# A change to a kernel

A Trainium2 kernel in Tile. Each change is traced through the code before it is run; then its result is given, and at the end why.

## The inputs

From the reference program:

~~~python
D_MODEL = 2048
BATCH = 1
SEQ = 1024
DEPTH = 1
DEC_BATCH = 1
DEC_SEQ = 256
PAST_LEN = 128
HEAD_DIM = 128
N_HEADS_A = 8
N_KV_A = 2
N_HEADS_B = 8
D_A = N_HEADS_A * HEAD_DIM
D_KV_A = N_KV_A * HEAD_DIM
D_B = N_HEADS_B * HEAD_DIM
D_MIX = D_A + D_B
D_IN = D_A + 2 * D_KV_A + D_A + 4 * D_B
N_META = 16
GRID_W = 64
WIN_R_MAX = 8
WIN_C = 16
Q_BLOCK = 128
ROPE_THETA = 10000.0
EPS = 1e-6
kernel_name = "hymba_gqa_natten_encoder"
_drawn_inputs = setup_inputs
def setup_inputs(seed: int = 0) -> dict:
    key = jax.random.key(seed)
    ks = jax.random.split(key, 12)
    f32 = jnp.float32
    return {
        "x_prompt": jax.random.normal(ks[0], (BATCH, SEQ, D_MODEL), f32),
        "x_sample": jax.random.normal(ks[1], (DEC_BATCH, DEC_SEQ, D_MODEL), f32),
        "meta_tokens": jax.random.normal(ks[2], (N_META, D_MODEL), f32),
        "norm_w": 1.0 + 0.02 * jax.random.normal(ks[3], (DEPTH, D_MODEL), f32),
        "w_in": jax.random.normal(ks[4], (DEPTH, D_MODEL, D_IN), f32) * D_MODEL ** -0.5,
        "q_norm_a": 1.0 + 0.02 * jax.random.normal(ks[5], (DEPTH, HEAD_DIM), f32),
        "k_norm_a": 1.0 + 0.02 * jax.random.normal(ks[6], (DEPTH, HEAD_DIM), f32),
        "q_norm_b": 1.0 + 0.02 * jax.random.normal(ks[7], (DEPTH, HEAD_DIM), f32),
        "k_norm_b": 1.0 + 0.02 * jax.random.normal(ks[8], (DEPTH, HEAD_DIM), f32),
        "rpb": 0.1 * jax.random.normal(ks[9], (DEPTH, N_HEADS_B, 2 * WIN_R_MAX - 1, 2 * WIN_C - 1), f32),
        "w_out": jax.random.normal(ks[10], (DEPTH, D_MIX, D_MODEL), f32) * D_MIX ** -0.5,
    }
def setup_inputs(seed=0):
    import zlib
    import numpy as np
    out = dict(_drawn_inputs(seed))
    spreads = {}
    factors = {'norm_w': 8.0,
     'q_norm_a': 8.0,
     'k_norm_a': 8.0,
     'q_norm_b': 8.0,
     'k_norm_b': 8.0,
     'rpb': 8.0}
    for name, (base, spread) in spreads.items():
        noise = np.random.default_rng([zlib.crc32(name.encode()), seed]).standard_normal(out[name].shape)
        drawn = base * np.exp(spread * noise) if base else spread * noise
        out[name] = __import__('jax').numpy.asarray(drawn.astype(out[name].dtype))
    for name, factor in factors.items():
        out[name] = (out[name] * factor).astype(out[name].dtype)
    return out
~~~

## The kernel

This version passes the check below. Parts that the changes do not touch are left out, as marked.

~~~python
# ... lines 1 to 4 stand in the diff
import concourse.bass_isa as bass_isa
import concourse.tile as tile
from concourse import mybir
from concourse.bass_utils import run_bass_kernel_spmd
from concourse.masks import make_identity
F32 = mybir.dt.float32
F32R = mybir.dt.float32r
BF16 = mybir.dt.bfloat16
AF = mybir.ActivationFunctionType
ALU = mybir.AluOpType
RED = bass_isa.ReduceOp
PSUM = bass.MemoryType.PSUM
DRAM = bass.MemoryType.DRAM
P = 128
DM = 2048
KT = 16
NMETA = 16
M3 = 3 * NMETA
ML = 4 * NMETA
NS = 256
NP = 1024
# ... lines 26 to 31 left out
ALIGN = 128
NH = 8
EPS = 1e-6
SCALE = 128 ** -0.5
NEG = -1e30
QB = 256
# ... lines 38 to 44 left out
WCH = 4
LAG = 6
TH = (NP + NS) // 2
NT = TH // P
FB = 512
FH = DM // 2
QA, KA, VA, ZA, QB_, KB, VB, ZB = 0, 8, 10, 12, 20, 28, 36, 44
AGAIN = {KA, VA, ZA} | {a + h for a in (QB_, KB, VB, ZB) for h in range(4, 8)}
class Kern:
    def __init__(self, tc, io):
        self.tc, self.nc, self.io = tc, tc.nc, io
    def split(self, hi, lo, full):
        nc = self.nc
        self.hi = nc.scalar.copy(hi, full).ins
        return nc.vector.tensor_tensor(out=lo, in0=full, in1=hi.bitcast(F32), op=ALU.subtract).ins
# ... lines 60 to 72 left out
    def load_x(self, kt):
        if kt < KT and kt not in self.xraw:
            r = self.xr.tile([P, T1], F32, tag="xr", name="xr")
            self.nc.sync.dma_start(r[:], self.io["x1"][:, kt, :])
            self.xraw[kt] = r[:]
    def square(self, kt):
        nc, r = self.nc, self.xraw[kt]
        if kt == 0:
# ... lines 81 to 84 left out
    def get_x(self, kt):
        nc = self.nc
        if kt not in self.xs:
            for i in range(kt, kt + 3):
                self.load_x(i)
            r = self.xraw[kt]
            t = self.x.tile([P, 2, T1], F32R, tag="x", name="x", align_bytes=ALIGN)
            h, l = t[:, 0, :], t[:, 1, :]
            w = self.nw[:, kt:kt + 1]
            nc.scalar.activation(h, r, AF.Copy, scale=w)
            nc.vector.scalar_tensor_tensor(out=l, in0=r, scalar=w, in1=h.bitcast(F32), op0=ALU.mult, op1=ALU.subtract)
            if kt >= LAG:
                self.square(kt - LAG)
            self.xs[kt] = [(h, l)]
            if kt == KT - 1:
# ... lines 100 to 102 left out
                for i in range(KT - LAG, KT):
                    self.square(i)
                self.token_scale(*self.scale, T1)
        return self.xs[kt]
    def load_x2(self, kt):
        nc, n = self.nc, T2 // 2
        nc.sync.dma_start(self.x2d[kt][:], self.io["x2"][:, kt, :])
        out = []
        for i in range(2):
            r = self.xr.tile([P, T1], F32, tag="xr", name="xq")
            nc.sync.dma_start(r[:, :n], self.io["x2"][:, kt, n * i:n * i + n])
            out.append(r[:, :n])
        return out
    def square_x2(self, kt, rs):
        nc, n = self.nc, T2 // 2
        rb = self.scale2[0]
        for i, r in enumerate(rs):
            c = rb[:, n * i:n * i + n]
            with self.tc.issue_after(self.lasthi):
                nc.scalar.activation(c if kt == 0 else r, r, AF.Square, scale=DM ** -0.5)
            if kt:
                with self.tc.issue_after(self.lastsplit):
                    nc.vector.tensor_tensor(out=c, in0=c, in1=r, op=ALU.add)
# ... lines 126 to 132 stand in the diff
            ta = self.x.tile([P, 2, NB], F32R, tag="xa", name="x", align_bytes=ALIGN)
            tb = self.xb.tile([P, NX], F32R, tag="xb", name="xb", align_bytes=ALIGN)
            o = 0
# ... lines 136 to 147 stand in the diff
        nc = self.nc
        nc.gpsimd.partition_all_reduce(eb[:], rb[:], P, RED.add)
        nc.vector.tensor_scalar(out=eb[:], in0=eb[:], scalar1=EPS, scalar2=None, op0=ALU.add)
        for o in range(0, T, 392):
            n = min(392, T - o)
            rr = self.rsqrt(eb[:, o:o + n], n)
            nc.scalar.mul(rb[:, o:o + n], rr[:], -1.0)
        nc.vector.tensor_scalar(out=eb[:], in0=eb[:], scalar1=EPS, scalar2=None, op0=ALU.mult)
    def strips(self, jobs, getx):
        nc, tc = self.nc, self.tc
# ... lines 158 to 167 stand in the diff
                        self.lastw = nc.sync.dma_start(w[:, i:e], self.io["w_in"][s][:, c * WCH + i:c * WCH + e, :]).ins
                    wh = wp.tile([P, WCH, P], F32R, tag="wh", name="wh")
                    wl = wp.tile([P, WCH, P], F32R, tag="wl", name="wl")
                    if self.second and s not in AGAIN:
                        nc.sync.dma_start(wl[:].bitcast(F32), self.wld[s][:, c * WCH:(c + 1) * WCH, :])
                        nc.scalar.copy(wh[:], w[:])
                    else:
                        for i, e in cuts:
                            self.lastsplit = self.split(wh[:, i:e], wl[:, i:e], w[:, i:e])
                            self.lasthi = self.hi
# ... lines 178 to 184 stand in the diff
                    first, last = kt == 0, kt == KT - 1
                    for (wh, wl), ps, (_, blocks, _) in zip(ws, out, jobs):
                        p, n = ps[b], blocks[b][1]
# ... lines 188 to 197 stand in the diff
        self.place += 1
    def put(self, n, f, *a):
        self.due.setdefault(self.place + n, []).append((f, *a))
    def qk_evac(self, ps, o, n, wc, rope, segs, full=None):
        nc = self.nc
        ms = self.ev.tile([P, n], F32, tag="ev", name="ms")
        nc.scalar.activation(ms[:], ps[:, :n], AF.Square, scale=P ** -0.5)
        m2 = self.ev.tile([P, n], F32, tag="ev", name="m2")
        nc.gpsimd.partition_all_reduce(m2[:], ms[:], P, RED.add)
        nc.vector.tensor_tensor(out=m2[:], in0=m2[:], in1=self.eb[:, o:o + n], op=ALU.add)
        if rope is not None:
            t = self.ev.tile([P, n], F32, tag="ev", name="t")
            nc.scalar.activation(t[:], ps[:, :n], AF.Copy, scale=wc)
            ts = self.ev.tile([P, n], F32, tag="ev", name="ts")
# ... lines 212 to 218 left out
        if rope is not None:
            nc.vector.tensor_tensor(out=r[:], in0=t[:], in1=r[:], op=ALU.mult)
        else:
            d = r[:] if full is None else full
            nc.vector.scalar_tensor_tensor(out=d, in0=ps[:, :n], scalar=wc, in1=r[:], op0=ALU.mult, op1=ALU.mult)
        for a, m, hi, lo in segs:
            if lo is None:
                nc.sync.dma_start(hi, r[:, a:a + m])
            else:
                self.split(hi, lo, r[:, a:a + m])
    def v_rows(self, ps, o, n):
        vt = self.ev.tile([P, n], F32, tag="ev", name="vt")
        self.nc.vector.tensor_tensor(out=vt[:], in0=ps[:, :n], in1=self.rb[:, o:o + n], op=ALU.mult)
        return vt
# ... lines 233 to 239 stand in the diff
        z = self.ev.tile([P, n], F32, tag="ev", name="z")
        nc.vector.tensor_tensor(out=z[:], in0=ps[:, :n], in1=self.rb[:, o:o + n], op=ALU.mult)
        a = self.ev.tile([P, n], F32, tag="ev", name="za")
        nc.scalar.activation(a[:], z[:], AF.Abs)
        nc.scalar.activation(a[:], a[:], AF.Exp, scale=-1.0)
        nc.scalar.activation(a[:], a[:], AF.Ln, bias=1.0)
        nc.vector.scalar_tensor_tensor(out=a[:], in0=z[:], scalar=0.0, in1=a[:], op0=ALU.min, op1=ALU.subtract)
        nc.scalar.activation(a[:], a[:], AF.Exp)
        for c, m, dst in segs:
            nc.vector.tensor_tensor(out=dst, in0=z[:, c:c + m], in1=a[:, c:c + m], op=ALU.mult)
    def meta_scores(self, pm, meta, qh, ql, scale):
# ... lines 251 to 257 stand in the diff
    def all_max(self, m1, sm):
        nc = self.nc
        nc.vector.tensor_tensor(out=m1[:NMETA], in0=m1[:NMETA], in1=sm[:NMETA], op=ALU.max)
        ma = self.t.tile([P, QB], F32, tag="t", name="ma")
        nc.gpsimd.partition_all_reduce(ma[:], m1[:], P, RED.max)
        return ma
    def meta_probs(self, sm, ma, es):
        nc = self.nc
        nc.vector.tensor_tensor(out=sm[:], in0=sm[:], in1=ma[:M3], op=ALU.subtract)
        nc.scalar.activation(sm[:], sm[:], AF.Exp, scale=es)
        pm3 = self.pms[self.npm % 2]
        self.npm += 1
        nc.scalar.copy(pm3[:M3], sm[:])
        nc.vector.tensor_tensor(out=pm3[32:M3], in0=sm[32:M3], in1=pm3[32:M3].bitcast(F32), op=ALU.subtract)
        return pm3
    def all_sum(self, a1, sm, tot=None):
        nc = self.nc
        nc.vector.tensor_tensor(out=a1[:NMETA], in0=a1[:NMETA], in1=sm[:NMETA], op=ALU.add)
        if tot is None:
            tot = self.t.tile([P, QB], F32, tag="t", name="tot")
        nc.gpsimd.partition_all_reduce(tot[:], a1[:], P, RED.add)
        return tot
    def put_y(self, po, tot, zs, ydst):
        nc = self.nc
        r = self.t.tile([P, QB], F32, tag="t", name="r")
        nc.scalar.activation(r[:], tot[:], AF.Ln)
        nc.scalar.activation(r[:], r[:], AF.Exp, scale=-1.0)
        nc.vector.tensor_tensor(out=tot[:], in0=tot[:], in1=r[:], op=ALU.mult)
        nc.vector.scalar_tensor_tensor(out=r[:], in0=tot[:], scalar=2.0, in1=r[:], op0=ALU.subtract, op1=ALU.mult)
        y = self.y.tile([P, QB], F32, tag="y", name="y")
        if len(zs.shape) == 3:
            nc.vector.tensor_tensor(out=y[:].rearrange("p (g r) -> p g r", g=4), in0=po[:].rearrange("p (g r) -> p g r", g=4),
                                    in1=zs, op=ALU.mult)
# ... lines 291 to 297 stand in the diff
        qh, ql = q[:, 0, :], q[:, 1, :]
        S = []
        mx = None
        for p in range(nt // 2):
            ps = self.sp.tile([P, 2, QB], F32, tag="sp", name="sp")
            for i in range(2):
                kh, kl = keys[2 * p + i]
                nc.tensor.matmul(ps[:, i, :], kh, qh, start=True, stop=False)
                nc.tensor.matmul(ps[:, i, :], kh, ql, start=False, stop=False)
                nc.tensor.matmul(ps[:, i, :], kl, qh, start=False, stop=True)
            s = self.s.tile([P, 2, QB], F32, tag="S", name="S")
            nc.scalar.copy(s[:], ps[:])
            S.append(s)
            if p == 1:
                mx = self.mx.tile([P, 2, QB], F32, tag="mx", name="mx")
                nc.vector.tensor_tensor(out=mx[:], in0=S[0][:], in1=ps[:], op=ALU.max)
            elif p > 1:
                nc.vector.tensor_tensor(out=mx[:], in0=mx[:], in1=ps[:], op=ALU.max)
        pm = self.sp.tile([P, 2, QB], F32, tag="sp", name="sm_ps")
        sm = self.meta_scores(pm[:, 0, :], meta, qh, ql, 1.0)
        src = S[0] if mx is None else mx
        m1 = self.t.tile([P, QB], F32, tag="t", name="m1")
        nc.vector.tensor_tensor(out=m1[:], in0=src[:, 0, :], in1=src[:, 1, :], op=ALU.max)
        ma = self.all_max(m1, sm)
        mb = ma[:].unsqueeze(1).to_broadcast([P, 2, QB])
        for p in range(nt // 2):
# ... lines 324 to 326 left out
            if p == 1:
                acc = self.mx.tile([P, 2, QB], F32, tag="mx", name="acc")
# ... lines 329 to 331 left out
        pm3 = self.meta_probs(sm, ma, SCALE)
        src = S[0] if nt == 2 else acc
        a1 = self.t.tile([P, QB], F32, tag="t", name="a1")
        nc.vector.tensor_tensor(out=a1[:], in0=src[:, 0, :], in1=src[:, 1, :], op=ALU.add)
        tot = self.all_sum(a1, sm)
        yield
        po = self.op.tile([P, QB], F32, tag="po", name="po")
        for j in range(nt):
            p, i = divmod(j, 2)
            if i == 0:
                ph = self.ph.tile([P, 2, QB], F32R, tag="ph", name="ph", align_bytes=ALIGN)
                pl = self.ph.tile([P, 2, QB], F32R, tag="pl", name="pl", align_bytes=ALIGN)
                self.split(ph[:], pl[:], S[p][:])
            vh, vl = vals[j]
            nc.tensor.matmul(po[:], vh, ph[:, i, :], start=j == 0, stop=False)
            nc.tensor.matmul(po[:], vl, ph[:, i, :], start=False, stop=False)
            nc.tensor.matmul(po[:], vh, pl[:, i, :], start=False, stop=False)
        nc.tensor.matmul(po[:], vmeta, pm3[:], start=False, stop=True)
        self.put_y(po, tot, zs, ydst)
    def attend_sample(self, q, zs, k, km, vals, vmeta, tab, ydst):
        nc = self.nc
        ps = self.sp.tile([P, 2, QB], F32, tag="sp", name="sp")
# ... lines 354 to 356 left out
        pm = self.sp.tile([P, 2, QB], F32, tag="sp", name="sm_ps")
        nc.tensor.matmul(pm[:M3, 0, :], km, q, start=True, stop=True)
        sm = self.sm.tile([M3, QB], F32, tag="Sm", name="Sm")
        nc.scalar.activation(sm[:], pm[:M3, 0, :], AF.Copy, scale=SCALE)
        s = self.s.tile([P, 2, QB], F32, tag="S", name="S")
        s = s[:].rearrange("p a b -> p (a b)")
        w = 2 * HALF
        nc.vector.scalar_tensor_tensor(out=s[:, :w], in0=ps[:, :w], scalar=SCALE, in1=tab, op0=ALU.mult, op1=ALU.add)
        def ap(t, off, dims):
            return bass.AP(t.tensor, t.offset + off, [list(t.ap[0])] + dims)
        def gather(name, op):
            m = self.t.tile([P, QB], F32, tag="t", name=name)
# ... lines 369 to 371 left out
        ma = self.all_max(gather("m1", ALU.max), sm)
# ... lines 373 to 375 left out
        pm3 = self.meta_probs(sm, ma, 1.0)
        tot = self.all_sum(gather("a1", ALU.add), sm)
        yield
        po = self.op.tile([P, QB], F32, tag="po", name="po")
# ... lines 380 to 382 left out
        self.put_y(po, tot, zs, ydst)
    def attend_strip(self, q, qf, zs, k, meta, vals, vmeta, tab, w, ydst):
        nc = self.nc
        qv = q[:].rearrange("p i (g r) -> p i g r", g=4)[:, :, :, 64 * w:64 * w + 64]
        qfv = qf[:].rearrange("p (g r) -> p g r", g=4)[:, :, 64 * w:64 * w + 64]
        groups = {0: (0, 2), 3: (2, 4), 1: (0, 3), 2: (1, 4)}
        pa = self.sp.tile([P, 2, QB], F32, tag="sp", name="sp")
        pb = self.sp.tile([P, 2, QB], F32, tag="sp", name="sp")
        sa = self.s.tile([P, 2, QB], F32, tag="S", name="S")
        sb = self.s.tile([P, 2, QB], F32, tag="S", name="S")
# ... lines 393 to 395 left out
        for t in (0, 3, 1, 2):
# ... lines 397 to 400 left out
            if t == 3:
                sm = self.meta_scores(pa[:, 256:], meta, qv[:, 0], qv[:, 1], SCALE)
        ty = WTYPE[w]
        for x, y, n, o in ((sa, pa, 256, 64), (sb, pb, 384, 0)):
            nc.vector.scalar_tensor_tensor(out=x[:, :n], in0=y[:, :n], scalar=SCALE, in1=tab[:, ty, o:o + n],
                                           op0=ALU.mult, op1=ALU.add)
        def ap(t, off, dims):
            return bass.AP(t.tensor, t.offset + off, [list(t.ap[0])] + dims)
        def gather(name, op):
            m = self.t.tile([P, QB], F32, tag="t", name=name)
# ... lines 411 to 415 left out
        ma = self.all_max(gather("m1", ALU.max), sm)
# ... lines 417 to 421 left out
        pm3 = self.meta_probs(sm, ma, 1.0)
        tot = self.mx.tile([P, 2, QB], F32, tag="mx", name="tot")[:, 0, :]
        self.all_sum(gather("a1", ALU.add), sm, tot)
        yield
        po = self.op.tile([P, QB], F32, tag="po", name="po")
        nc.tensor.matmul(po[:], vmeta, pm3[:], start=True, stop=False)
        for t in (0, 3, 1, 2):
            a, e = groups[t]
            nc.tensor.matmul(po[:, 64 * a:64 * e], vals[:, t, :], part(sa, sb, t), start=False, stop=t == 2)
        self.put_y(po, tot, zs, ydst)
    def bias_table(self, h, name, shape):
        tab = self.tab.tile([P, *shape], F32, tag="bt", name=name)
        with self.tc.issue_after(self.lastw):
            self.nc.sync.dma_start(tab[:], self.io[name][h])
        return tab
    def rows_out(self, vt, n, dst, o):
        nc = self.nc
        for a in range(0, n, 4 * P):
            offs = range(a, min(n, a + 4 * P), P)
            full = [x for x in offs if x + P <= n]
            t = self.ev.tile([P, 4, P], F32, tag="ev", name="vl")
# ... lines 443 to 449 stand in the diff
            if f < len(offs):
                m = n - offs[f]
                t = self.ev.tile([m, P], F32, tag="ev", name="vl")
                nc.scalar.copy(t[:], tp[:m, f, :])
                nc.sync.dma_start(dst[o + n - m:o + n], t[:])
    def copy_km(self, k):
        km = self.k.tile([P, 8, NMETA], F32R, tag="km", name="km")[:, :7]
        for i, c, n in ((0, 0, 4), (1, 4, 3)):
            self.nc.scalar.copy(km[:, c:c + n], k[:, i, :].bitcast(F32).unsqueeze(1).to_broadcast([P, n, NMETA]))
        return km.rearrange("p c m -> p (c m)")
    def load_vm(self, g):
        vm3 = self.vm3s[g % len(self.vm3s)]
        self.nc.sync.dma_start(vm3[:M3].bitcast(F32), self.vmd[g][:])
        return vm3
    def meta_tiles(self):
        self.npm = 0
        self.pms = [self.mt.tile([P, QB], F32R, tag=f"Pm{i}", name="Pm") for i in range(2)]
        self.vm3s = [self.mt.tile([P, P], F32R, tag="vm", name="vm3")]
        for t in (*self.pms, *self.vm3s):
            self.nc.gpsimd.memset(t[:].bitcast(F32), 0.0)
# ... lines 470 to 477 stand in the diff
            if 0 <= kt < KT:
                with self.tc.issue_after(self.lastw):
                    self.xsq[kt] = self.load_x2(kt)
            if self.projected == 48:
                self.early = self.lastw
        jobs = [(p[0], p[1], [p[3] if len(p) > 3 else (self.pp, "pp")] * len(p[1])) for p in parts]
        out = self.strips(jobs, self.xs.__getitem__ if self.second else self.get_x)
        return [p[2](ps) for p, ps in zip(parts, out)]
    def w_sums(self):
        nc, w = self.nc, self.io["w_out"]
        def sub(out, a, b):
            nc.vector.tensor_tensor(out=out, in0=a, in1=b, op=ALU.subtract)
        for k in range(8):
            for o in range(0, FH, FB):
                q = {}
                for n, j, c in (("12", k, FH + o), ("11", k, o), ("22", 8 + k, FH + o), ("21", 8 + k, o)):
                    r = self.xr.tile([P, FB], F32, tag="xr", name="wq")
                    nc.sync.dma_start(r[:], w[:, j, c:c + FB])
                    q[n] = r[:]
                yield
                with self.tc.issue_after(self.lastsplit):
                    sub(q["11"], q["12"], q["11"])
                    sub(q["12"], q["22"], q["12"])
                    sub(q["22"], q["22"], q["11"])
                    sub(q["21"], q["22"], q["21"])
                for n, p in (("11", 5), ("12", 7), ("22", 6), ("21", 4)):
                    nc.sync.dma_start(self.td[p][:, k, o:o + FB], q[n])
# ... lines 505 to 511 stand in the diff
        self.start_chunk(T1)
        vm3s = self.vm3s
        self.vm3s = vm3s + [self.v.tile([P, P], F32R, tag="vmz", name="vm3")]
        nc.gpsimd.memset(self.vm3s[1][:].bitcast(F32), 0.0)
        nc.sync.dma_start(self.nw[:], io["norm_w"])
        self.load_x(0)
        wz = self.ev.tile([P, 2 * QB], BF16, tag="ev", name="wz")
        nc.vector.memset(wz[:], 0.0)
        warm = self.sp.tile([P, 2, QB], F32, tag="sp", name="warm")
        for _ in range(WARM):
            nc.tensor.matmul(warm[:].rearrange("p a b -> p (a b)"), wz[:, :P], wz[:], start=True, stop=True)
        rope = self.tab.tile([P, 2, T1], F32, tag="bt", name="rope")
        ct, st = rope[:, 0, :], rope[:, 1, :]
        B0, BQ = (0, T1), (0, NS + C1P)
        PM = NS + C1P
        def kb_strip(s, g, wc):
            kf = self.k.tile([P, T1], F32, tag="k1", name="kcf")
# ... lines 529 to 535 left out
        def qb_strip(s, h, wc):
            q = self.s.tile([P, 2, QB], F32, tag="S", name="qs")
# ... lines 538 to 545 left out
            kt_ = self.k.tile([P, 2, T1], F32R, tag="k1", name="kc1")
# ... lines 547 to 551 left out
        def v_strip(s, g):
            loc = g > 1
            vs = self.v.tile([P, 2 if loc else 4, P], F32 if loc else F32R, tag="v0", name="vs")
            vm = self.v.tile([NMETA, 2, P], F32R, tag="vm1", name="vm")
            def evac(ps):
                vt = self.v_rows(ps[0], *B0)
                self.split(vm[:, 0:1, :], vm[:, 1:2, :], self.v_turn(vt, [PM], NMETA))
                if loc:
                    nc.scalar.copy(vs[:], self.v_turn(vt, [0, P]))
                else:
                    self.split(vs[:, :2, :], vs[:, 2:, :], self.v_turn(vt, [0, P]))
                self.rows_out(vt[:, NS:PM], C1P, self.vn[g], 0)
                for i, j in enumerate((0, 1, 0)):
                    nc.sync.dma_start(self.vmd[g][NMETA * i:NMETA * (i + 1)], vm[:, j, :].bitcast(F32))
                return vs, self.load_vm(g)
            return s, [B0], evac
        def q_strip(s, h, wc, rope):
            q = self.s.tile([P, 2, QB], F32R, tag="S", name="qs")
            def evac(ps):
                o, n = BQ
                qp = [self.ev.tile([P, C1P], F32R, tag="ev", name="qp") for _ in range(2)]
# ... lines 573 to 578 left out
        def z_strip(s, h):
            z = self.zlater = self.mx.tile([P, QB], F32, tag="mx", name="zs")
            def evac(ps):
                zp = self.ev.tile([P, C1P], F32, tag="ev", name="zp")
                self.z_evac(ps[0], *BQ, [(0, NS, z[:]), (NS, C1P, zp[:])])
                nc.sync.dma_start(self.zd[h][:, :C1P], zp[:])
                return z
            return s, [BQ], evac
        def run(h, q, z, k, v, vm, tab):
            k, km = k
            ydst = self.yd[h // 8][:, NP // P:, h % 8, :]
            if tab is not None:
                return self.attend_sample(q, z[:], k, km, v, vm[:], tab, ydst)
            keys = [(k[:, 0, P * j:P * j + P], k[:, 1, P * j:P * j + P]) for j in range(2)]
            return self.attend(q, z[:], keys, km, [(v[:, j, :], v[:, 2 + j, :]) for j in range(2)], vm[:], ydst)
        def later(h, args):
            def parts():
                yield from run(h, *args())
            g = parts()
            for n in PARTS:
                self.put(n, next, g, None)
        pr = self.project
        kw, qw, kwb, qwb = (self.nqkw[:, i:i + 1] for i in (1, 0, 3, 2))
        for g in range(2):
            if g == 0:
                self.consts = [(self.qkw[:], io["qkw"]), (ct, io["ropec"][:, :T1]), (st, io["ropes"][:, :T1])]
                k, (v, vm), z = pr(k_strip(KA, 0, kw, True), v_strip(VA, 0), z_strip(ZA, 0))
                self.woff = 300
            else:
                k, = pr(k_strip(KA + g, g, kw, True))
                (v, vm), = pr(v_strip(VA + g, g))
            for h in range(4 * g, 4 * g + 4):
                if h:
                    z, = pr(z_strip(ZA + h, h))
                q, = pr(q_strip(QA + h, h, qw, True))
                later(h, lambda a=(q, z, k, v, vm, None): a)
# ... lines 615 to 622 stand in the diff
                got["z"] = self.zlater
                got["tab"] = self.bias_table(h, "bs", (2 * HALF,))[:]
# ... lines 625 to 632 stand in the diff
        nc, io = self.nc, self.io
        self.vm3s = self.vm3s[:1]
        self.second = True
        self.xs = {}
        self.rb, self.eb = self.scale2
        rope = self.tab.tile([P, 2, T2], F32, tag="bt", name="rope2")
        ct, st = rope[:, 0, :], rope[:, 1, :]
        self.consts = [(ct, io["ropec"][:, T1:]), (st, io["ropes"][:, T1:])]
        self.load_all_x()
        BL = [(0, NB), (NB, T2 - NB)]
        def k_first(g):
            t = self.k.tile([P, 2 * NP + 2 * NMETA], F32R, tag="k1", name="kf", align_bytes=ALIGN)
            k, m = (x.rearrange("p (i n) -> p i n", i=2) for x in (t[:, :2 * NP], t[:, 2 * NP:]))
            nc.sync.dma_start(k[:, :, :C1P].bitcast(F32), self.kd[g][:, :, :C1P])
            nc.sync.dma_start(m.bitcast(F32), self.kd[g][:, :, C1P:])
# ... lines 648 to 667 left out
        def v_windows(h):
            v = []
            for i in range(2):
                t = self.v.tile([P, 8, P], F32, tag=f"v{i}", name="vw", align_bytes=ALIGN)
                for j in range(2):
                    o = 32 * WIN0[2 * i + j]
                    nc.sync.dma_start(t[:, 4 * j:4 * j + 4, :], self.vn[2 + h][:].rearrange("(t p) d -> p t d", t=4)[o:o + P])
                    v.append(t[:, 4 * j:4 * j + 4, :])
# ... lines 676 to 685 left out
        def z_strip(s, h):
            z = self.z.tile([P, NP], F32, tag="z", name="z")
            nc.sync.dma_start(z[:, :C1P], self.zd[h][:, :C1P])
            def evac(ps):
                for p, (o, n) in zip(ps, BL):
                    self.z_evac(p, o, n, [(0, n, z[:, C1P + o:C1P + o + n])])
                return z
            return s, BL, evac
# ... lines 694 to 706 left out
            k = self.k.tile([P, NP + NMETA], F32, tag="k1", name="kfull", align_bytes=ALIGN)
# ... lines 708 to 715 left out
        def q_load(h):
            qf = self.qf.tile([P, NP], F32, tag="qf", name="qfull")
            nc.sync.dma_start(qf[:, :C1P], self.qfd[h][:])
            nc.sync.dma_start(qf[:, C1P:], self.q2d[h][:])
            q = self.q.tile([P, 2, NP], F32R, tag="q", name="q", align_bytes=ALIGN)
            self.split(q[:, 0, :], q[:, 1, :], qf[:])
            return q, qf
# ... lines 723 to 728 left out
        def run(h, q, z, k, v):
            (k, km), (v, vm) = k, v
            for b in range(4):
                c = slice(QB * b, QB * b + QB)
                keys = [(k[:, 0, o:o + P], k[:, 1, o:o + P]) for o in range(0, NP, P)]
                for _ in self.attend(q[:, :, c], z[:, c], keys, km, v, vm[:], self.yd[0][:, 2 * b:2 * b + 2, h, :]):
                    pass
        kq, vz, blocks = {}, {}, {}
        def load_kq(h):
            kq[h] = k_load(2 + h), self.bias_table(h, "bt", (3, 384)), q_load(8 + h)
        def load_vz(h):
            vz[h] = v_windows(h), z_load(8 + h)
        def scores(h, b):
            (k, km), tab, (q, qf) = kq[h]
            (v, vm), z = vz[h]
            blocks[h, b] = self.attend_strip(q, qf, strips_of(z[:])[:, :, 64 * b:64 * b + 64], k, km, v[b], vm[:], tab, b,
                                             self.yd[1][:, b // 2:NP // P:2, h, 64 * (b % 2):64 * (b % 2) + 64])
# ... lines 746 to 751 stand in the diff
                o = 4 + 6 * h
                for b in range(4):
                    todo += [(o + b, 2, scores, h, b), (o + b + 2, 0, values, h, b)]
                if h + 2 < NH:
                    todo += [(max(o + 3, 8 * h - 2), 3, load_kq, h + 1), (max(o + 5, 8 * h), 1, load_vz, h + 1)]
            todo.append((LATE - 2, 3, load_kq, NH - 1))
            for n, _, f, *a in sorted(todo, key=lambda x: x[:2]):
                self.put(n, f, *a)
        pr = self.project
        kw, qw, kwb, qwb = (self.nqkw[:, i:i + 1] for i in (1, 0, 3, 2))
        late = []
        for h in range(NH):
            late += [v_rows_of(VB + h, 2 + h), qk_late(KB + h, kwb, self.k2d[2 + h]), qk_late(QB_ + h, qwb, self.q2d[8 + h]),
                     z_late(ZB + h, self.zd[8 + h])]
        def fill(n):
            for _ in range(min(n, len(late))):
                pr(late.pop(0))
        for g in range(2):
            if g == 0:
                k, _ = pr(k_strip(KA, 0, kw, True), v_rows_of(VA, 0))
            else:
                k, = pr(k_strip(KA + g, g, kw, True))
                pr(v_rows_of(VA + g, g))
            v = v_tiles(g)
            for h in range(4 * g, 4 * g + 4):
                z, = pr(z_strip(ZA + h, h) + (((self.sp, "sp"),) if h == 0 else ()))
                q, = pr(q_strip(QA + h, h, qw, True))
                run(h, q, z, k, v)
                fill(FILL)
# ... lines 781 to 787 stand in the diff
                if 0 <= b < 4:
                    self.put(n, f, NH - 1, b)
    def in_order(self, traced):
        cur = self.nc.cur_bb.bb.instructions
        last = {}
        for n, i in enumerate(cur):
            if n >= traced and i.engine in last:
                self.tc.add_manual_dep(i, last[i.engine], mybir.DependencyInfo(
                    mybir.DependencyClass.NoSync, mybir.DependencyReason.DATA), reason="in_order")
            last[i.engine] = i.name
        return len(cur)
    def y_load(self, p, t):
        def half(i, h):
            r = self.yr.tile([P, 8, P], F32, tag="yr", name="yr")
            self.nc.sync.dma_start(r[:], self.yd[i][:, NT * h + t])
            return r[:]
        if p in (1, 2):
            los = [self.w.tile([P, WCH, P], F32R, tag="wl", name="yl") for _ in range(2)]
            for i, l in enumerate(los):
                self.lasty = self.nc.sync.dma_start(l[:].bitcast(F32), self.yd[p - 1][:, t, WCH * i:WCH * i + WCH]).ins
            return los
        return [half(*x) for x in {7: [(0, 0), (0, 1)], 5: [(0, 1), (1, 1)], 6: [(0, 0)], 3: [(1, 0)], 4: [(1, 1)]}[p]]
    def y_operand(self, p, t, r):
        nc = self.nc
        if p in (1, 2):
            his, los, full = [], r, [l[:].bitcast(F32) for l in r]
            for l, f in zip(los, full):
                his.append(self.w.tile([P, WCH, P], F32R, tag="wh", name="yh"))
# ... lines 816 to 827 left out
        for i in range(2):
            his.append(self.w.tile([P, WCH, P], F32R, tag="wh", name="yh"))
            los.append(self.w.tile([P, WCH, P], F32R, tag="wl", name="yl"))
            self.split(his[i][:], los[i][:], v[:, WCH * i:WCH * i + WCH])
# ... lines 832 to 835 left out
        r = self.xb.tile([P, FB], F32, tag="xb", name="ww", align_bytes=ALIGN)[:]
# ... lines 837 to 845 left out
    def x_load(self, p, t, b):
# ... lines 847 to 850 left out
        self.nc.sync.dma_start(o[:], self.io["xr"][:, NT * h + t, FH * c + FB * b:][:, :FB])
        return o
    def products(self, ws, y):
        nc = self.nc
        ps = self.pq.tile([P, FB], F32, tag="pq", name="pq")
        for k in range(8):
            wh, wl = ws[k][:, 0, :], ws[k][:, 1, :]
            yh, yl = (a[k // WCH][:, k % WCH, :] for a in y)
            nc.tensor.matmul(ps[:], yh, wh, start=k == 0, stop=False)
            nc.tensor.matmul(ps[:], yh, wl, start=False, stop=False)
            self.lastmm = nc.tensor.matmul(ps[:], yl, wh, start=False, stop=k == 7).ins
# ... lines 862 to 888 left out
    def store(self, o, p, t, b):
        c, h = {2: (0, 0), 7: (1, 1), 3: (1, 0), 4: (0, 1)}[p]
        self.nc.sync.dma_start(self.io["y"][:, NT * h + t, FH * c + FB * b:][:, :FB], o[:])
    def outproj(self, end_attention):
        self.U, self.V = {}, {}
        order = (1, 2, 5, 6, 7, 3, 4)
        N = 2 * NT * len(order)
        def step(n):
            q, r = divmod(n, 2 * NT)
            return order[q], *divmod(r, 2)
        def tile_of(m):
            return order[m // NT], m % NT
        M = NT * len(order)
        yr, ys, wr, ws, x, out = {}, {}, {}, {}, {}, {}
        def load_y(m):
            if m < M and m not in yr:
                yr[m] = self.y_load(*tile_of(m))
        def make_y(m):
            if m < M:
                load_y(m)
                ys[m] = self.y_operand(*tile_of(m), yr.pop(m))
# ... lines 910 to 912 left out
        def make_w(q, j):
            if q < len(order):
                ws[q, j] = self.w_operand(wr.pop((q, j)))
        load_y(0)
        for j in range(16):
            if j == 12:
                load_y(1)
# ... lines 920 to 924 left out
        for n in range(N):
            p, t, b = step(n)
            q, m = n // (2 * NT), n // 2
            if n == 2 * NT:
                end_attention()
                traced = len(self.nc.cur_bb.bb.instructions)
            if n - 2 in out:
                self.store(out.pop(n - 2), *step(n - 2))
            last = t == NT - 1
            if NT - 3 <= t < NT - 1:
                with self.tc.issue_after(self.lasty):
                    for j in range(4):
                        load_w(q + 1, 8 * (t - NT + 3) + 4 * b + j)
            if q:
                for i in (n, n + 1, n + 2):
                    if i < N and i not in x:
                        x[i] = self.x_load(*step(i))
# ... lines 942 to 947 stand in the diff
                make_y(m + 1)
            ps = self.products([ws[q, 8 * b + k] for k in range(8)], ys[m])
            if last:
                for k in range(8):
                    make_w(q + 1, 8 * b + k)
            o = self.out_sums(p, 2 * t + b, ps, x.pop(n, None))
            if o:
                out[n] = o
            self.run_due()
            if traced:
                traced = self.in_order(traced)
        for n in sorted(out):
            self.store(out[n], *step(n))
    def build(self):
        tc, nc, io = self.tc, self.nc, self.io
        self.woff = 300
        nc.scalar.preload_act_table_set("natural_log_exp_and_others")
        with tc.tile_pool(name="dr", bufs=1, space=DRAM) as dp, tc.tile_pool(name="const", bufs=1) as cp, \
                tc.tile_pool(name="raw", bufs=3) as self.raw, tc.tile_pool(name="w", bufs=4) as self.w:
# ... lines 967 to 969 left out
            self.vmd = [dp.tile([M3, P], F32, name=f"vmd{g}") for g in range(10)]
# ... lines 971 to 975 left out
            self.yd = [dp.tile([P, 2 * NT, 8, P], F32, name=f"yd{i}") for i in range(2)]
            self.x2d = [dp.tile([P, T2], F32, name=f"x2d{k}") for k in range(KT)]
            self.wld = [dp.tile([P, KT, P], F32, name=f"wld{c}") for c in range(52)]
            self.td = {p: dp.tile([P, 8, FH], F32, name=f"td{p}") for p in (5, 6, 7, 4)}
            self.ident = cp.tile([P, P], F32, name="ident")
            make_identity(nc, self.ident)
            self.nw = cp.tile([P, KT], F32, name="nw")
            self.nqkw = cp.tile([P, 4], F32, name="nqkw")
            self.qkw = cp.tile([P, 4], F32, name="qkw")
            with ExitStack() as ps, ExitStack() as es_y:
                def pool(stack, name, bufs, **kw):
                    setattr(self, name, stack.enter_context(tc.tile_pool(name=name, bufs=bufs, **kw)))
                for name, bufs in (("sp", 2), ("op", 1), ("tp", 1)):
                    pool(ps, name, bufs, space=PSUM)
                es_pp, es_one, es_x, es_attn, es_proj, es_late = (ExitStack() for _ in range(6))
                kw = {"reuse_waits": "tile"}
                pool(ps, "pad", 1, side="right")
                self.pad.tile([P, 24], F32, name="pad")
                pool(es_one, "one2", 1, side="right")
# ... lines 995 to 1001 stand in the diff
                    for name, bufs in (("raw", 5), ("tab", 1), ("k", 2), ("v", 2), *work[:-2], ("mx", 3), work[-1], ("y", 2), ("one", 1), ("ev", 9), ("xr", 10), ("w1", 2)):
                        pool(es_1, name, bufs)
                    self.chunk1()
                self.raw = raw
# ... lines 1006 to 1012 stand in the diff
                es_pp.close()
                pool(es_y, "pq", 4, space=PSUM, **kw)
                pool(es_late, "us", 8, side="right", **kw)
                def end_attention():
                    es_attn.close()
                    for name, bufs in (("yr", 4), ("ysp", 1), ("vs", 2 * NT), ("ob", 5)):
                        pool(es_y, name, bufs, **kw)
                    self.ysum = [self.ysp.tile([P, 8, P], F32, tag=f"ys{k}", name="ysum") for k in range(NT)]
                self.outproj(end_attention)
                es_late.close()
                es_x.close()
                es_one.close()
def _grid(rows):
    g, c, r, b = np.meshgrid(np.arange(rows // 4), np.arange(8), np.arange(4), np.arange(8), indexing="ij")
    r, c = (4 * g + r).reshape(-1), (8 * c + b).reshape(-1)
    return r * 64 + c, r, c
def _constants():
    half = 64
    inv = (np.float32(10000.0) ** (-np.arange(0, half, 2, dtype=np.float32) / np.float32(half))).astype(np.float32)
    (_, rs, cs), (_, rp, cp) = _grid(NS // 64), _grid(NP // 64)
# ... lines 1033 to 1058 left out
def _lay(x):
    return np.ascontiguousarray(x.reshape(x.shape[0], KT, P).transpose(2, 1, 0))
def _strips(w):
    n = w.shape[1] // P
    return np.ascontiguousarray(w.reshape(KT, P, n, P).transpose(2, 1, 0, 3))
def _rows(a):
    return np.ascontiguousarray(a.reshape(-1, P, a.shape[1]).transpose(1, 0, 2))
def kernel(x_prompt, x_sample, meta_tokens, norm_w, w_in, q_norm_a, k_norm_a, q_norm_b, k_norm_b, rpb, w_out):
# ... lines 1067 to 1072 left out
    ins = {
        "x1": _lay(x[:T1]), "x2": _lay(x[T1:]),
        "norm_w": np.ascontiguousarray(a["norm_w"][0].reshape(KT, P).T),
# ... lines 1076 to 1080 left out
    outs = {"y": (P, 2 * NT, DM)}
    nc = bacc.Bacc("TRN2", target_bir_lowering=False, num_devices=1, dynamic_dma_scratch_size=4096)
    io = {k: nc.dram_tensor(f"in_{k}", v.shape, mybir.dt.from_np(v.dtype), kind="ExternalInput").ap() for k, v in ins.items()}
# ... lines 1084 to 1086 left out
    r = run_bass_kernel_spmd(nc, [{f"in_{k}": v for k, v in ins.items()}], core_ids=[0])
# ... lines 1088 to 1091 left out
~~~

## The check

Each version is built for the chip and then run in the instruction-level simulator with its race detector on. The run must end, and the outputs must be finite and agree with the reference within bounds. A version can fail by a data race, a semaphore race, a deadlock, NaN or inf, wrong values, a read of memory that it has not written, or a refusal by the build. The simulator fills memory that was never written with NaN and refuses most reads of bytes that still belong to an earlier tile. Tile gives a tile its slot at its first write; tiles of one tag take their slots in the order in which the code first writes them, while other ready work may be reordered; a deadlock over slots is found when the kernel is built. The race detector takes semaphore waits and drains, with what follows from them, as order. Queue order serves between TensorE's matmuls and transposes, except in the row-tile case below; on another engine it does not order a compute instruction's write after an earlier compute instruction's read, whatever the distance. It also counts as data races, when nothing orders them, two engines on one PSUM bank and 32-partition quadrant, reads included; two matmuls from different row tiles of one tiling mode into one bank and quadrant; and two Pool instructions in which different Q7 cores both read or both write the same 16 partitions, the cores being counted from each operand's start partition. A wait on an engine's compute instruction covers its earlier compute instructions. Most reads of SBUF or PSUM bytes last written under another tensor's name are refused, padding included.

## Change 1, to the kernel above

~~~diff
--- before.py
+++ after.py
@@ -1,4 +1,4 @@
-from contextlib import ExitStack, nullcontext
+from contextlib import ExitStack
 import numpy as np
 import concourse.bacc as bacc
 import concourse.bass as bass
@@ -126,7 +126,7 @@
         if kt == KT - 1:
             self.token_scale(*self.scale2, T2)
     def load_all_x(self):
-        nc, self.xload = self.nc, {}
+        nc = self.nc
         for kt in range(KT):
             w = self.nw[:, kt:kt + 1]
             self.xs[kt] = []
@@ -136,12 +136,11 @@
             for h, l in ((ta[:, 0], ta[:, 1]), (tb[:, :NT2], tb[:, NX - NT2:])):
                 r, n = l.bitcast(F32), l.shape[1]
                 with self.tc.issue_after(self.early):
-                    self.xload[kt] = nc.sync.dma_start(r, self.x2d[kt][:, o:o + n]).ins
+                    nc.sync.dma_start(r, self.x2d[kt][:, o:o + n])
                 nc.scalar.activation(h, r, AF.Copy, scale=w)
                 nc.vector.scalar_tensor_tensor(out=l, in0=r, scalar=w, in1=h.bitcast(F32), op0=ALU.mult, op1=ALU.subtract)
                 self.xs[kt].append((h, l))
                 o += n
-        self.behind = [None] + [self.xload[c] for c in range(WCH - 1, KT, WCH)]
         for d, c in self.consts:
             nc.sync.dma_start(d, c)
     def token_scale(self, rb, eb, T):
@@ -158,10 +157,9 @@
         out = [[pool.tile([P, 512], F32, tag=tag, name="pp") for pool, tag in pools] for _, _, pools in jobs]
         for c in range(KT // WCH):
             ws = []
-            behind = self.behind.pop(0) if self.behind else None
             for j, (s, _, _) in enumerate(jobs):
                 wp = self.w if j < 2 else self.w1
-                with tc.high_priority(offset=self.woff), tc.issue_after(behind) if behind else nullcontext():
+                with tc.high_priority(offset=self.woff):
                     w = self.raw.tile([P, WCH, P], F32, tag="raw", name="wr")
                     cuts = ((0, 1), (1, WCH)) if self.projected == 3 and c == 0 and not self.second else ((0, WCH),)
                     for i, e in cuts:
@@ -178,7 +176,8 @@
                 ws.append((wh, wl))
                 if not self.second and s not in AGAIN:
                     nc.sync.dma_start(self.wld[s][:, c * WCH:(c + 1) * WCH, :], wl[:].bitcast(F32))
-            for b in range(len(jobs[0][1])):
+            nb = len(jobs[0][1])
+            for b in range(nb)[::-1] if self.turn else range(nb):
                 for k in range(WCH):
                     kt = c * WCH + k
                     xh, xl = getx(kt)[b]
@@ -188,10 +187,21 @@
                         nc.tensor.matmul(p[:, :n], wh[:, k, :], xh[:, :n], start=first, stop=False)
                         nc.tensor.matmul(p[:, :n], wh[:, k, :], xl[:, :n], start=False, stop=False)
                         self.lastmm = nc.tensor.matmul(p[:, :n], wl[:, k, :], xh[:, :n], start=False, stop=last).ins
+            if self.second and self.turned:
+                for i in self.turned:
+                    tc.add_manual_dep(i, self.lastmm.name, mybir.DependencyInfo(
+                        mybir.DependencyClass.NoSync, mybir.DependencyReason.DATA), reason="turned")
+                self.turned = None
             if c % 2:
                 self.run_due()
         return out
+    def turn_ins(self, i):
+        if not self.second:
+            self.turned.append(i)
     def run_due(self):
+        if self.late:
+            self.tc.add_manual_dep(self.late.pop(0), self.lastmm.name, mybir.DependencyInfo(
+                mybir.DependencyClass.Sync, mybir.DependencyReason.DATA), reason="late store")
         for f, *a in self.due.pop(self.place, ()):
             with self.tc.issue_after(self.lastmm):
                 f(*a)
@@ -233,7 +243,7 @@
     def v_turn(self, vt, offs, m=P):
         tp = self.tp.tile([P, 4, P], F32, tag="tp", name="tp")
         for i, o in enumerate(offs):
-            self.nc.tensor.transpose(tp[:m, i, :], vt[:, o:o + m], self.ident[:])
+            self.turn_ins(self.nc.tensor.transpose(tp[:m, i, :], vt[:, o:o + m], self.ident[:]).ins)
         return tp[:m, :len(offs), :]
     def z_evac(self, ps, o, n, segs):
         nc = self.nc
@@ -251,7 +261,8 @@
         nc = self.nc
         nc.tensor.matmul(pm[:ML + M3], meta, qh, start=True, stop=False)
         nc.tensor.matmul(pm[:ML + M3], meta, ql, start=False, stop=True)
-        sm, sl = (self.sm.tile([M3, QB], F32, tag=n, name=n) for n in ("Sm", "Sl"))
+        sm = self.sm.tile([M3, QB], F32, tag="Sm", name="Sm")
+        sl = self.t.tile([P, QB], F32, tag="t", name="Sl")[:M3]
         nc.scalar.activation(sl[:], pm[ML:ML + M3], AF.Copy, scale=scale)
         nc.vector.scalar_tensor_tensor(out=sm[:], in0=pm[:M3], scalar=scale, in1=sl[:], op0=ALU.mult, op1=ALU.add)
         return sm
@@ -291,7 +302,7 @@
         else:
             nc.vector.tensor_tensor(out=y[:], in0=po[:], in1=zs, op=ALU.mult)
         nc.vector.scalar_tensor_tensor(out=y[:], in0=y[:], scalar=-1.0, in1=r[:], op0=ALU.mult, op1=ALU.mult)
-        nc.sync.dma_start(ydst, y[:].rearrange("p (g r) -> p g r", g=ydst.shape[1]))
+        self.ystore = nc.sync.dma_start(ydst, y[:].rearrange("p (g r) -> p g r", g=ydst.shape[1])).ins
     def attend(self, q, zs, keys, meta, vals, vmeta, ydst):
         nc = self.nc
         nt = len(keys)
@@ -443,7 +454,7 @@
             tp = self.tp.tile([P, 4, P], F32, tag="tp", name="tp")
             for i, x in enumerate(offs):
                 m = min(P, n - x)
-                nc.tensor.transpose(tp[:m, i, :], vt[:, x:x + m], self.ident[:])
+                self.turn_ins(nc.tensor.transpose(tp[:m, i, :], vt[:, x:x + m], self.ident[:]).ins)
             f = len(full)
             nc.scalar.copy(t[:, :f, :], tp[:, :f, :])
             nc.sync.dma_start(dst[o + a:o + a + P * f].rearrange("(t p) d -> p t d", p=P), t[:, :f, :])
@@ -470,8 +481,9 @@
     def project(self, *parts):
         if not self.second:
             self.projected += len(parts)
-            if self.projected > 18:
-                next(self.sums, None)
+            if self.projected > 20:
+                for _ in range(len(parts)):
+                    next(self.sums, None)
             kt = self.projected - 33
             for i in [i for i in self.xsq if i < kt]:
                 self.square_x2(i, self.xsq.pop(i))
@@ -505,7 +517,8 @@
                 yield
     def chunk1(self):
         nc, io = self.nc, self.io
-        self.due, self.place, self.behind = {}, 0, []
+        self.turned = []
+        self.due, self.place, self.late, self.turn = {}, 0, [], False
         self.woff, self.second, self.projected, self.sums = 0, False, 0, self.w_sums()
         self.scale2 = [self.one2.tile([P, T2], F32, tag=n, name=n) for n in ("rb2", "eb2")]
         self.xsq = {}
@@ -615,8 +628,8 @@
         for h in range(8):
             kj, qj = kb_strip(KB + h, 2 + h, kwb), qb_strip(QB_ + h, 8 + h, qwb)
             k, = pr(kj)
+            q, = pr(qj)
             if h < 7:
-                q, = pr(qj)
                 got = {}
                 later(8 + h, lambda q=q, k=k, g=got: (q, g["z"], k, *g["v"], g["tab"]))
                 vj, zj = v_strip(VB + h, 2 + h), z_strip(ZB + h, 8 + h)
@@ -625,8 +638,8 @@
                 got["v"], = pr(vj)
                 pr(zj)
             else:
-                v = pr(v_strip(VB + h, 2 + h))[0]
-                q, z = pr(qj, z_strip(ZB + h, 8 + h))
+                self.turned = []
+                v, z = pr(v_strip(VB + h, 2 + h), z_strip(ZB + h, 8 + h))
                 for _ in run(8 + h, q, z, k, *v, self.bias_table(h, "bs", (2 * HALF,))[:]):
                     pass
     def chunk2(self):
@@ -746,6 +759,7 @@
             next(blocks[h, b])
         def values(h, b):
             next(blocks.pop((h, b)), None)
+            self.late.append(self.ystore)
         def local_heads():
             todo = []
             for h in range(NH - 1):
@@ -781,7 +795,9 @@
         load_kq(0)
         load_vz(0)
         local_heads()
-        fill(len(late))
+        fill(len(late) - 1)
+        self.turn = True
+        fill(1)
         load_vz(NH - 1)
         for n in range(6):
             for f, b in ((values, n - 2), (scores, n)):
@@ -942,6 +958,8 @@
             direct = m + 1 < 2 * NT
             if direct:
                 (load_y, make_y)[b](m + 1)
+                if m + 2 == 2 * NT:
+                    load_y(m + 2)
             elif m + 2 < M:
                 load_y(m + 2)
             if b == 0 and not direct:
@@ -995,7 +1013,7 @@
                 pool(es_pp, "pp", 4, space=PSUM)
                 pool(ps, "mt", 1)
                 self.meta_tiles()
-                work = (("s", 5), ("ph", 2), ("sm", 2), ("mx", 2), ("t", 6))
+                work = (("s", 5), ("ph", 2), ("sm", 2), ("mx", 2), ("t", 7))
                 raw = self.raw
                 with ExitStack() as es_1:
                     pool(es_1, "x", 16, side="right")
@@ -1006,7 +1024,7 @@
                 pool(es_x, "x", 16, side="right", **kw)
                 pool(es_x, "xb", 16, side="right", **kw)
                 pool(es_proj, "ev", 8, side="right", **kw)
-                for name, bufs in (("k", 1), ("v", 1), ("tab", 1), ("q", 1), ("z", 1), *work, ("y", 1), ("qf", 1)):
+                for name, bufs in (("k", 1), ("v", 1), ("tab", 1), ("q", 1), ("z", 1), *work, ("y", 2), ("qf", 1)):
                     pool(es_attn, name, bufs, **kw)
                 self.chunk2()
                 es_proj.close()
~~~

### Trace

1. Hunks in order.
- Import, `load_all_x`, `strips` head: `xload`, `behind` and the `issue_after(behind)` on weight loads go.
- `strips` block loop: order reversed under `self.turn`; NoSync edges from the `turned` transposes to `lastmm`.
- `turn_ins`, `run_due`: transposes are collected in chunk1; a Sync edge joins a queued store to `lastmm`.
- `v_turn`, `rows_out`: transposes into tag `tp` are recorded.
- `meta_scores`: `sl` moves from pool `sm` to pool `t`, tag "t".
- `put_y`: the store is kept as `ystore`.
- `project`: `sums` advances from `projected > 20`, once per part.
- `chunk1`: new state; head 7 projects `q` alone, then `v` and `z` together.
- `values` queues `ystore`; the last late strip runs with `turn`.
- `outproj`: one more `load_y`.
- Pools: `t` 6 to 7; `y` 1 to 2 in chunk2.

2. Does `w_sums` still finish? `KA, VA, ZA` give `projected` = 3. Head 0 adds q (4); heads 1 to 3 add z and q (10); g=1 adds k and v (12); heads 4 to 7 reach 20.
- The generator has 8 × 2 = 16 rounds with two yields each (after the loads, and the `yield` above `def chunk1`). The last stores to `td` are traced by call 32, as far as the printed lines show.
- Old code: calls at 19 to 50 make 32, and the final pair at 52 makes 33.
- New code: calls at 21 to 50 make 30, and the pair at 52 makes two more. That is 32 exactly, and call 32 writes k=7, o=512 of `td[5,7,6,4]`.
- All of `td` is written, with no call to spare.

3. `xr` slots at the end. At `projected` = 52, call 31 takes four tiles of tag "xr" and call 32 subtracts under `issue_after(self.lastsplit)`, the last split of the qb strip.
- `kt = projected - 33` ran from 0 at 33 to 15 at 48; `square_x2(15)` ran at 49. No `xq` tile is live, so 4 of 10 slots are used.
- `projected == 48` still occurs (z of head 6: 20 + 4·7), so `early` is set.

4. Head 7 reordered. The jobs are `v_strip` (B0) and `z_strip` (BQ), one block each, so two "pp" tiles of 4. Both use `self.w` since j < 2, which takes two `wh` and two `wl` per chunk of 4 slots.
- `VB+7` and `ZB+7` are in `AGAIN`, so both are split and not stored.
- `q` holds one "S" slot of 5 across this projection. `run_due` fires twice per strip, and the attention deferred for head 6 takes its `s` and frees it without needing head 7.
- `z = self.zlater` takes "mx", 3 slots in chunk1: z of head 6 is released by its `put_y`, which needs nothing of head 7. `PARTS` is left out.
- `vm3s[9 % 2]` is the tile used by g=7, whose attention was traced long before. `load_vm(8)` for head 6 uses the other tile.

5. The `turned` edges. `self.turned = []` is reset before the last projection, so the list holds head 7's transposes only: `v_turn` at `[PM]`, `v_turn` at `[0, P]`, and those of `rows_out`. Any due work in that strip is traced before the evac.
- In chunk2, `pr(k_strip(KA...), v_rows_of(VA, 0))` is first. After c=0, each transpose gets an edge with the last matmul of that chunk, then `turned = None`. `turn_ins` appends only when `not self.second`, so None is never appended to.
- Direction: `in_order` passes the later instruction first and the earlier name second, so the first argument waits. The transposes therefore queue behind the first chunk2 matmuls.
- Is there a cycle? Those matmuls need `x` and `xb` tiles, weights and four "pp" slots (2 jobs × 2 blocks). The transposes need `vt` (pool `ev` of chunk1), `ident` and "tp".
- The v tile in "pp" is released once `v_rows` has read it into `vt`, before any transpose. The z tile is released by `z_evac`, which needs no transpose. All four slots come free.
- Chunk2's `x` is on the right side over chunk1's `x`, whose readers are chunk1's projection matmuls. The weights use the outer `raw` and `w`. None waits for `vt` or for head 7's attention.
- The rope constants and `k_first` sit in left pools over chunk1's space, but only the evac needs them, not the c=0 matmuls. No cycle appears in the printed lines; lines 995 to 1012 place the pools only in part.

6. `sl` under tag "t". It is written by the ScalarE copy to `[:M3]` = 48 partitions and read over the same 48 by the next VectorE instruction. Both SBUF operands start at partition 0; the one PSUM input is `pm[:M3]`.
- In `attend` the sequence is Sl, m1, ma, a1, tot, r: six tiles in 7 slots.
- In `attend_strip` it is Sl, m1, ma, a1, with r later; `tot` is in "mx". Sl dies at once, so in `attend_strip` no long-lived tile holds a slot of tag "t".
- Space: "Sl" leaves `sm` (−2 KiB), `t` gains 1 KiB, `y` gains 1 KiB in chunk2. Net zero there, −1 KiB in chunk1.

7. The late store. `values` runs inside `run_due`, after the pop, so its `ystore` is popped at the next `run_due` and made to wait for the `lastmm` traced half a strip later.
- Block n's `y` tile is held until then. With 2 slots, block n+1's `put_y` has a free slot. Block n+2 needs store n, whose matmul was traced before block n+2.
- Could that matmul depend on the store? Its weight loads share the sync queue, but the edge is known to the scheduler, which places the store after instructions the matmul depends on.
- Each `run_due` queues at most one `values` (places o+2 to o+5, o = 4+6h), and pops one. The queue does not grow.

8. Head 7 in `outproj`. `values` is put at n = 2 to 5; each store waits for `products`' last matmul of the following step.
- NT = 5. Steps 0 to 9 are p=1 and read `yd[0]`.
- `yd[1]` is first loaded for m=5, by `load_y(m + 1)` at n=8. The last store is traced by then and its edge names a matmul on `yd[0]` data. The load follows the stores by the tile's tracked write, and no cycle forms.

9. Reversed blocks. With `turn`, b=1 runs before b=0 in each chunk. Each block has its own `ps[b]` bank, and `first, last` depend on `kt` only, so every group starts at kt=0 and stops at kt=15. `ps` is indexed by b, so the evac is unchanged.

10. Extra `load_y`. `m + 2 == 10` gives m=8, n=16 and 17, after `end_attention` at n=10 created `yr`. `tile_of(10)` is p=5, t=0: two "yr" tiles of 4. The second call is blocked by `m not in yr`. At m=9, `load_y(11)` takes the other two, and `make_y(10)` pops entry 10. The slots suffice.

11. Removing `behind` drops NoSync edges only. The x tiles and weight tiles keep their data edges and do not wait for each other's slots.

12. Weighing. No fault follows from the printed lines. The riskiest additions are the `turned` edges, closed by `v_rows` freeing the PSUM slot before the transposes and by `x` lying on `side="right"`, and the Sync late store, closed by `("y", 2)`. A slot deadlock at build is the remaining possible failure. The forecast is a pass.

Verdict before the run: it passes the check (chance of passing: 77 in 100).

### Result

The version deadlocked.

~~~text
DeadlockException: Deadlock detected!
Tile ww_20299 (needed by I-20300, InstDMACopy from kernel.py::856) is waiting for a slot of tag 'xb' of pool 'xb' (bufs=16); all of that tag's slots are held by xb_6682, xb_6690, xb_6698, xb_6706, xb_6714, xb_6722, xb_6730, xb_6738, xb_6746, xb_6754, xb_6762, xb_6770, xb_6778, xb_6786, xb_6794, xb_6802.
Tile kf_10975 (needed by I-10976, InstDMACopy from kernel.py::659) is waiting for a slot of tag 'k1' of pool 'k' (bufs=1); all of that tag's slots are held by kf_6811.
Tile pp_6820 (needed by I-6860, InstMatmult from kernel.py::187) is waiting for a slot of tag 'pp' (without tag= or offset=, a tile's tag is its name) of pool 'pp' (bufs=4); all of that tag's slots are held by pp_6398, pp_6817, pp_6818, pp_6819.
Tile wh_7145 (needed by I-7147, InstTensorCopy from kernel.py::58) is waiting for a slot of tag 'wh' (without tag= or offset=, a tile's tag is its name) of pool 'w' (bufs=4); all of that tag's slots are held by wh_6829, wh_6889, wh_6949, wh_7009.
Tile wr_7233 (needed by I-7234, InstDMACopy from kernel.py::166) is waiting for a slot of tag 'raw' of pool 'raw' (bufs=3); all of that tag's slots are held by wr_7143, wr_7173, wr_7203.
If the tiles on a line above must be live at the same time, raise bufs= for their tag or give some of them another tag.
  line 1103, in kernel: with tile.TileContext(nc, schedule_with_timeline_sim=True) as tc:
~~~

## Trying a fix

The `pp` line shows `pp_6820`, job 1's block 1 in chunk2's first projection, blocked by `pp_6398`, likely head 7's z tile. `pr(v_strip, z_strip)` evacuates v first, so in tag `ev` the tiles run `vt`, `vl`, then z's. Tiles of one tag are first written in code order: z's first write follows the `vl` copy, which needs the `rows_out` transposes. The new `turned` edges put those behind c=0's `lastmm`, which needs `pp_6820`. That closes a cycle; the `wh`, `wr`, `kf` and `ww` lines follow from it. The change's joint v and z projection, with these edges, set it off. The repair must free z's bank before any turned transpose. Projecting z first does so and keeps the edges; a fifth `pp` slot would cost PSUM. No other printed projection fills `turned`.

~~~diff
--- before.py
+++ after.py
@@ -640,5 +640,5 @@
             else:
                 self.turned = []
-                v, z = pr(v_strip(VB + h, 2 + h), z_strip(ZB + h, 8 + h))
+                z, v = pr(z_strip(ZB + h, 8 + h), v_strip(VB + h, 2 + h))
                 for _ in run(8 + h, q, z, k, *v, self.bias_table(h, "bs", (2 * HALF,))[:]):
                     pass
~~~

The z evacuation now writes `z`, `za` and `zp` before `vt` and `vl`, and `v_rows` reads v's bank before the transposes. Both `pp` slots come free, so all four tiles of chunk2's first projection can be written and c=0's `lastmm` releases the transposes. No tile is added and `ev` keeps nine slots. The remaining risk is a later fault that this deadlock hid, such as in the late stores or pool reuse. A pass is likelier. Chance of passing: 82 in 100.

The patched version passed the check.

The run confirms the cure and that no later deadlock was hidden; the patched version was not run on a chip. It gives up v's earlier place in evacuation. "The repair must free z's bank before any turned transpose" is false: making the edge name block 0's last matmul would also break the cycle. "No other printed projection fills `turned`" is false: earlier `v_turn` and `rows_out` calls in chunk1 do; `self.turned = []` empties it. "The change's joint v and z projection, with these edges, set it off" blames too much: with the old calls and these edges, q and z would still have been evacuated after `vl`, so the edges and v's place before z suffice.

## Why change 1 failed

The rule that decides the case comes from the check's description: tiles of one tag are first written in the order in which the code writes them. Head 7's z tile in PSUM is therefore released only when `z_evac` can take its own turn in the tag "ev".

Before the change, `vl` also came before z's tile in "ev", with head 7's q tiles between them. No edge held the transposes behind a chunk2 matmul, so that order was harmless.

On a chip. The build stops while the instructions are being ordered, so no program exists and nothing reaches a chip.

The trace in hindsight. Step 5 asked the right question and counted the four "pp" slots correctly, then closed it falsely: "The z tile is released by `z_evac`, which needs no transpose. All four slots come free." It followed data dependencies alone and assumed that `z_evac` could write its tile at any time.

The printed code showed otherwise: `rows_out` and `z_evac` both take tiles with `tag="ev"`, and `return [p[2](ps) for p, ps in zip(parts, out)]` follows the order of the parts. With the stated rule, three slots come free and four are needed.

Step 12 inherited the error: it closed the `turned` edges with `v_rows` freeing the v slot and never weighed the z slot. It did name a slot deadlock at build as the remaining possible failure. Step 5's "No cycle appears in the printed lines" and step 12's "No fault follows from the printed lines" are false as well. The counts in steps 2, 3 and 10 hold on recount (30 + 2 = 32 calls; `projected == 48` at head 6). The patched version passed with every other part of the change in place.

To carry over. When a manual edge delays instructions behind a later matmul, count the slots that matmul needs, and for each older holder check whether its reader needs the delayed instructions, or writes a tile whose tag has an earlier tile first written only after them.
